# Two-layer trunk: dilated attention, short convolution, chunk mixing, product-key expert retrieval

A Trainium2 kernel in raw Bass, and a series of changes to it. Each change is traced through the code, then its result is given.

Each of two layers normalises 288 tokens, runs attention, a convolution and a chunk-mixing branch, and then a product-key retrieval that adds 288 columns of gathered expert rows to the outputs. In the retrieval, PE computes queries and scores, ACT copies them to SBUF, DVE picks the top 16 per head in ten parts, and Pool gathers rows into the thirteen slots of `ring`. DVE's `dots` and ACT's `weigh` turn two columns at a time into weighted diagonals in a 16-slot `diag`, which PE multiplies with the rows. One large `arena` is reused by attention views, weight chunks and gather slots. Counting semaphores such as `qf_done`, `score_ps`, `idx_done`, `gate_done` and `v_used` order the engines.

## The inputs

The reference program's inputs, by name, type and shape:

~~~text
x_prompt: float32 [1, 256, 1024]
x_sample: float32 [8, 4, 1024]
cache_a_kv_w128: float32 [2, 8, 128, 2, 2, 64]
cache_a_kv_w512: float32 [2, 8, 512, 2, 2, 64]
cache_a_kv_w2048: float32 [2, 8, 2048, 2, 2, 64]
state_b_conv: float32 [2, 8, 2, 320]
rel_bias: float32 [32, 6]
norm_mix: float32 [2, 1024]
w_in: float32 [2, 1024, 2752]
q_norm: float32 [2, 64]
k_norm: float32 [2, 64]
conv_w: float32 [2, 3, 320]
c_v_norm: float32 [2, 5, 64]
c_ws: float32 [2, 5, 128, 128]
c_bs: float32 [2, 5, 128]
w_out: float32 [2, 1024, 1024]
norm_ffn: float32 [2, 1024]
peer_wq: float32 [2, 1024, 2048]
peer_k1: float32 [2, 128, 128]
peer_k2: float32 [2, 128, 128]
peer_u: float32 [2, 16384, 1024]
peer_v: float32 [2, 16384, 1024]
~~~

## The kernel

This version passes the check below. Parts that the changes do not touch are left out, as marked.

~~~python
from contextlib import ExitStack
import numpy as np
import concourse.bass as bass
from concourse import mybir
F32 = mybir.dt.float32
U32 = mybir.dt.uint32
ACT = mybir.ActivationFunctionType
ALU = mybir.AluOpType
AX = mybir.AxisListType
P = 128
D = 1024
DEPTH = 2
SEQ = 256
NB, NT = 8, 4
NS = NB * NT
TOKENS = SEQ + NS
TILES = 3
ROWS = (P, P, NS)
T0 = (0, P, 2 * P)
HD = 64
GROUPS = ((128, 1), (512, 4), (2048, 16))
NG = len(GROUPS)
HEADS = 2 * NG
AW = HEADS * HD
BW = (D - AW) // 2
CW = D - AW - BW
CH = CW // HD
IN_COLS = 3 * AW + 3 * BW + 2 * CW
KCH = D // P
TOK_W = 352
TOK = AW + CW
W_SLOT = KCH * TOK_W
PAIR = 2 * P
OUTS = ("A0", "A1", "B0", "B1", "q0", "q1", "q2", "k0", "k1", "k2", "AS", "BS", "xb0", "gc0", "xb1", "gc1",
        "T1", "T2", "u1", "u2", "mx0", "mx1", "gb0", "gb1")
BY_DVE = ("gc0", "gc1", "T2", "mx0", "mx1")
BY_ACT = tuple(n for n in OUTS if n not in BY_DVE or n == "T2")
CHUNKS = (("A", ("A0", "A1")), ("B", ("B0", "B1")), (0, ("q0", "q1")), (1, ("q2", "k0")), (2, ("k1", "k2")),
          ("A", ("AS",)), ("B", ("BS",)), (3, ("xb0", "gc0")), (4, ("xb1", "gc1")), (5, ("T1", "T2")),
          (6, ("u1", "u2")), (7, ("gb0", "gb1")))
N_IN, N_OUT, N_Q = len(CHUNKS), 4, 8
N_W = N_IN + N_OUT + 2
CHUNK_OF = {name: c for c, (_, names) in enumerate(CHUNKS) for name in names}
IN_DONE = [OUTS.index(names[-1]) + 1 for _, names in CHUNKS]
N_BUCKETS = 32
REL_MAX = 2048
NEG = -1e30
EPS = 1e-6
SCALE = HD ** -0.5
PH = 8
NK = 128
NE = NK * NK
TOP = 16
PICKS = PH * TOP
GROUP = 2
COLS = 2 * PICKS + PICKS // 4
GROUPS_A_LAYER = COLS // GROUP
TILE_END = (2 * PICKS // 2 // GROUP, 2 * PICKS // GROUP, COLS // GROUP)
PARTS = ((0, 0, 1), (0, 1, 1), (0, 2, 2), (0, 4, 2), (0, 6, 2), (1, 0, 2), (1, 2, 2), (1, 4, 2), (1, 6, 2), (2, 0, 2))
NP = len(PARTS)
COL0 = (0, 16, 32, 64, 96, 128, 160, 192, 224, 256)
PART_AT = {c: p for p, c in enumerate(COL0)}
TOP_AFTER = (None, None, 1, 10, 20, 31, 43, 55, 71, 83)
MERGE_AFTER = (None, None, 3, 12, 23, 34, 46, 58, 74, 86)
PICK_AFTER = (None, None, 5, 16, 26, 38, 50, 62, 78, 90)
GATE_AFTER = (None, 0, 6, 18, 29, 41, 53, 65, 81, 93)
COPY_AFTER = (None, None, None, None, None, 18, 20, 30, 42, 54)
QUERY_AT = {1: (4, 0), 3: (4, 1), 5: (5, 0), 7: (5, 1), 9: (6, 0), 11: (6, 1), 13: (7, 0), 15: (7, 1)}
XN_GROUP = 58
PITCH = 384
LOW = -3.0e38
SLOTS = 13
SLOT_ORDER = (0, 1, 8, 9, 10, 7, 2, 3, 4, 5, 6, 11, 12)
FIRST_WRING, FIRST_QF = 9, 11
NOT_BEFORE = {4: 14, 5: 22, 6: 30, 11: 42, 12: 42}
BEFORE_W = 24
def slot_table():
    slot, before, use, count, last = [], [], [], [0] * SLOTS, [None] * SLOTS
    at = 0
    for n in range(COLS):
        while True:
            j = SLOT_ORDER[at % SLOTS]
            at += 1
            if n < NOT_BEFORE.get(j, 0):
                continue
            if FIRST_WRING <= j < FIRST_QF and n >= COLS - BEFORE_W:
                continue
            break
        slot.append(j)
        before.append(last[j])
        count[j] += 1
        use.append(count[j])
        last[j] = n
    return slot, before, use, count, max(last[FIRST_WRING:FIRST_QF])
SLOT_OF, BEFORE, USE, USES, LAST_WRING = slot_table()
# ... lines 96 to 101 left out
def shape_constants():
    prompt = np.zeros((N_BUCKETS + 1, NG, PITCH), np.float32)
    for g, (win, dil) in enumerate(GROUPS):
        for u in range(PITCH - 1):
            d = 255 - u
            if 0 <= d <= win and d % dil == 0:
# ... lines 108 to 141 left out
    sixteen = np.tile(np.arange(TOP, dtype=np.float32), (P, 1))
# ... lines 143 to 146 left out
def trunk(nc, io):
    ctx = ExitStack()
    with ctx:
        def sb(name, shape, dt=F32):
            return ctx.enter_context(nc.sbuf_tensor(name, shape, dt))
        def sem(name):
            return ctx.enter_context(nc.semaphore(name))
        xr = sb("xr", [P, KCH, TOKENS])
        xn = sb("xn", [P, TILES, D])
        xt = sb("xt", [P, KCH, TOKENS])
        yt = sb("yt", [P, KCH, TOKENS])
# ... lines 158 to 164 left out
        junk = sb("junk", [P, D])
        arena = sb("arena", [P, 16384])
        qf = sb("qf", [P, 16, TOKENS])
        scores = sb("scores", [P, 16 * NK])
        cand = sb("cand", [P, 16 * NK])
        diag = sb("diag", [P, 16, P])
        gains = sb("gains", [P, DEPTH, 2 * KCH + 2])
        gcv = sb("gcv", [P, DEPTH, CW])
        cwt = sb("cwt", [P, DEPTH, 3, 3])
        brow = sb("brow", [CH, DEPTH, P])
# ... lines 175 to 180 left out
        eps = sb("eps", [P, 1])
        hcv = sb("hcv", [P, TILES, CH])
        crt = sb("crt", [P, 3, 2 + 2 * NB])
        nmax = sb("nmax", [P, HEADS])
# ... lines 185 to 204 left out
        hid = sb("hid", [P, COLS])
        act = sb("act", [P, COLS])
        weight = sb("weight", [P, COLS])
        flat_yt = yt[:, :, :].rearrange("p k n -> p (k n)")
        flat_w = wring[:, :, :].rearrange("p s n -> p (s n)")
        flat_qf = qf[:, :, :].rearrange("p a n -> p (a n)")
        flat_xn = xn[:, :, :].rearrange("p i n -> p (i n)")
        flat_diag = diag[:, :, :].rearrange("p s n -> p (s n)")
        ring = [arena[:, 2 * D * j:2 * D * (j + 1)] for j in range(8)]
        ring += [flat_yt[:, 0:2 * D], flat_w[:, 0:2 * D], flat_w[:, 2 * D:4 * D], flat_qf[:, 0:2 * D], flat_qf[:, 2 * D:4 * D]]
        at = 0
        def take(n):
            nonlocal at
            at += n
            return arena[:, at - n:at]
        raw = take(6 * TOKENS).rearrange("p (j n) -> p j n", j=6)
        sqb = take(6 * TOKENS).rearrange("p (j n) -> p j n", j=6)
        tok = take(TILES * TOK).rearrange("p (i n) -> p i n", i=TILES)
        qt = take(NG * TOKENS).rearrange("p (g n) -> p g n", g=NG)
        kt = take(NG * TOKENS).rearrange("p (g n) -> p g n", g=NG)
        lgp = take(2 * HEADS * 2 * P).rearrange("p (a h n) -> p a h n", a=2, h=HEADS)
        lgs = take(HEADS * (P + NS)).rearrange("p (h n) -> p h n", h=HEADS)
        zt = take(3 * (SEQ + 2)).rearrange("p (c n) -> p c n", c=3)
        zs = take(3 * NB * 6).rearrange("p (c b t) -> p c b t", c=3, b=NB)
        xbt = take(3 * TOKENS).rearrange("p (c n) -> p c n", c=3)
        gt = take(3 * TOKENS).rearrange("p (c n) -> p c n", c=3)
        gu = take(3 * TOKENS).rearrange("p (c n) -> p c n", c=3)
        lgt = take(HEADS * NS).rearrange("p (h n) -> p h n", h=HEADS)
        pts = take(HEADS * NS).rearrange("p (h n) -> p h n", h=HEADS)
        pte = take(HEADS * NS).rearrange("p (h n) -> p h n", h=HEADS)
        pnew = take(NG * NS).rearrange("p (g n) -> p g n", g=NG)
        acc = xbt
        sqv = lgp[:, 0, :, :].rearrange("p h n -> p (h n)")[:, 0:TILES * CW].rearrange("p (i n) -> p i n", i=TILES)
        kc = flat_qf[:, 0:4 * 9 * P].rearrange("p (s c n) -> p s c n", s=4, c=9)
        vc_low = arena[:, 0:3 * 9 * P].rearrange("p (s c n) -> p s c n", s=3, c=9)
        vc = [vc_low[:, b] for b in range(3)] + [cand[:, 0:9 * P].rearrange("p (c n) -> p c n", c=9)] + [kc[:, b] for b in range(4)]
        kq = cand[:, 0:NT * AW].rearrange("p (t n) -> p t n", t=NT)
        qbs = [scores[:, 0:NT * AW].rearrange("p (t n) -> p t n", t=NT), flat_xn[:, 0:NT * AW].rearrange("p (t n) -> p t n", t=NT)]
        pt1 = flat_xn[:, NT * AW:NT * AW + 12 * P].rearrange("p (s n) -> p s n", s=12)
        pt0 = flat_diag[:, 0:6 * P].rearrange("p (s n) -> p s n", s=6)
        kvn = flat_diag[0:NS, 6 * P:12 * P].rearrange("p (k n) -> p k n", k=2)
        qrow = flat_diag[0:NS, 12 * P:15 * P]
        wide = arena[:, 0:HEADS * PITCH].rearrange("p (h n) -> p h n", h=HEADS)
        cprompt = flat_qf[0:N_BUCKETS + 1, 0:NG * PITCH].rearrange("p (g n) -> p g n", g=NG)
        csample = flat_qf[0:N_BUCKETS + 1, 1200:1200 + NG * NT * (P + NS)].rearrange("p (g t n) -> p g t n", g=NG, t=NT)
        cturn = flat_qf[0:N_BUCKETS + 1, 3200:3200 + NT * NS]
        cother = flat_qf[0:NS, 3400:3400 + P + NS]
        relw = cand[0:N_BUCKETS + 1, 0:HEADS * P].rearrange("p (h n) -> p h n", h=HEADS)
        relt = cand[0:N_BUCKETS + 1, 1024:1024 + HEADS * P].rearrange("p (h n) -> p h n", h=HEADS)
        bank = [ctx.enter_context(nc.psum_tensor(f"bank{i}", [P, 512], F32)) for i in range(8)]
        lg_ps = {1: (((0, 2), bank[4][:, 0:512]), ((1, 3), bank[5][:, 0:512]), ((4,), bank[6][:, 0:256]), ((5,), bank[7][:, 0:256])),
                 0: (((0, 2, 4), bank[3][:, 0:384]), ((1, 3, 5), bank[4][:, 0:384]))}
        new_ps = [bank[b][0:NS, 0:NG * NS].rearrange("p (h n) -> p h n", h=NG) for b in (7, 3)]
        old_ps = [bank[b][0:NS, 0:3 * P].rearrange("p (h n) -> p h n", h=3) for b in (7, 3)]
        prob_banks = {1: (bank[5], bank[6], bank[7]), 0: (bank[3], bank[4])}
        ya_bank = {1: bank[6], 0: bank[5]}
        pts_ps = bank[6][:, 0:HEADS * NS].rearrange("p (h n) -> p h n", h=HEADS)
        pte_ps = bank[6][:, 256:256 + HEADS * NS].rearrange("p (h n) -> p h n", h=HEADS)
        pnew_sum = bank[7][:, 0:NG * NS].rearrange("p (g n) -> p g n", g=NG)
        pv_sum = bank[3][:, 0:NG * NS * 2].rearrange("p (g h n) -> p g h n", g=NG, h=2)
        ms_of = (3, 4, 5, 3, 4, 5)
        score_bank = (6, 7, 6, 7, 6, 0, 1, 2, 3, 7)
        skew = nc.dram_tensor("skew", (HEADS, P, PITCH), F32, kind="Internal").ap()
        qrows = nc.dram_tensor("qrows", (NS, AW), F32, kind="Internal").ap()
        x_loaded, const_loaded, wss_clear, small_loaded = sem("x_loaded"), sem("const_loaded"), sem("wss_clear"), sem("small_loaded")
        mask_loaded, mix_ready = sem("mask_loaded"), sem("mix_ready")
        rel_ready, bias_ps, bias_wide, bias_sample = sem("rel_ready"), sem("bias_ps"), sem("bias_wide"), sem("bias_sample")
        skew_written, toep_loaded = sem("skew_written"), sem("toep_loaded")
        w_loaded = [sem("w_loaded0"), sem("w_loaded1")]
# ... lines 274 to 294 left out
        N_ROWS = 2 + NG * NT + 2 + 1
        ident = ident2[:, 0, :]
        def tile_of(group):
            return 0 if group < TILE_END[0] else 1 if group < TILE_END[1] else 2
        def region(p):
            _, h0, heads = PARTS[p]
            return 2 * NK * h0, 2 * NK * (h0 + heads)
        def cols_of(i):
            return slice(T0[i], T0[i] + ROWS[i])
        def ms_bank(i):
            return bank[(2, 0, 7)[i]]
        def wq_home(chunk):
            return ring[chunk] if chunk < N_Q - 1 else flat_xn[:, D:3 * D]
        def out_bank(name):
            return bank[OUTS.index(name) % 3]
        def by_act(l, name):
            return len(BY_ACT) * l + BY_ACT.index(name) + 1
        def by_dve(l, name):
            return len(BY_DVE) * l + BY_DVE.index(name) + 1
        block = ctx.enter_context(nc.Block())
        @block.sync
        def _(sp):
# ... lines 317 to 326 left out
            def load_w(l, c):
# ... lines 328 to 337 left out
                sp.dma_start(dst, src).then_inc(w_loaded[c % 2], 16)
            def load_q(l, chunk):
                sp.dma_start(wq_home(chunk), io["peer_wq"][l, chunk]).then_inc(wq_loaded[chunk - 2], 16)
            load_w(0, 0)
            load_w(0, 1)
# ... lines 343 to 350 left out
            for l in range(DEPTH):
# ... lines 352 to 365 left out
                load_q(l, 7)
            for i in range(TILES):
                sp.wait_ge(x_done, 3 * (DEPTH - 1) + i + 1)
                if i < 2:
# ... lines 370 to 376 left out
        def _(pool):
            pool.wait_ge(bias_wide, 1)
            pool.dma_start(skew.rearrange("h p n -> p h n"), wide[:, :, :]).then_inc(skew_written, 16)
            for l in range(DEPTH):
                pool.dma_start(wmt[:, l, :, :], io["mix_cols"][l]).then_inc(mask_loaded, 16)
# ... lines 382 to 387 left out
            pool.dma_start(toep[:, :, :], bass.AP(tensor=skew.tensor, offset=P - 1,
                                                  ap=[[PITCH - 1, P], [P * PITCH, HEADS], [1, 2 * P]])).then_inc(toep_loaded, 16)
            def load_k(l, b):
                pool.dma_start(kc[:, b % 4], io["cache_rows"][l, b, 0]).then_inc(k_in[b % 4], 16)
            def load_v(l, b):
                pool.dma_start(vc[b], io["cache_rows"][l, b, 1]).then_inc(v_in[b], 16)
            def load_q(b):
                pool.dma_start(qbs[b % 2], qrows.rearrange("(b t) n -> b t n", t=NT)[b].partition_broadcast(P)).then_inc(q_in[b % 2], 16)
            for l in range(0, DEPTH):
# ... lines 397 to 442 left out
                for n in range(COLS):
                    j = SLOT_OF[n]
                    if n in PART_AT:
                        pool.wait_ge(idx_done, NP * l + PART_AT[n] + 1)
                    if BEFORE[n] is not None:
                        pool.wait_ge(v_used, COLS * l + BEFORE[n] + 1)
                    elif j == FIRST_WRING:
# ... lines 450 to 452 left out
                    elif j == FIRST_QF:
                        pool.wait_ge(score_ps, NP * (l + 1))
                    pool.indirect_dma_start(
                        out=ring[j], out_offset=None, in_=io["peer_uv"],
                        in_offset=bass.IndirectOffsetOnAxis(ap=idx[:, n:n + 1], axis=0)).then_inc(row_in[j], 16)
        @block.scalar
        def _(a):
            for h in range(HEADS):
                a.wait_ge(bias_ps, h + 1)
                last = a.activation(wide[:, h, :], bank[h][:, 0:PITCH], ACT.Copy)
            last.then_inc(bias_wide, 1)
            a.wait_ge(x_loaded, 16)
            def norm_square(l, i):
                a.activation(xt[:, :, cols_of(i)], xr[:, :, cols_of(i)], ACT.Square).then_inc(sq_done, 1)
            def norm_root(l, i):
                a.wait_ge(ms_ps, 3 * l + i + 1)
                a.activation(rs[:, cols_of(i)], ms_bank(i)[:, 0:ROWS[i]], ACT.Sqrt, bias=eps[:, 0:1]).then_inc(root_done, 1)
            def y_copy(l, i):
                b0 = 4 + 2 * (i % 2)
                a.wait_ge(v_used, COLS * l + GROUP * TILE_END[i])
                for half in range(2):
                    last = a.activation(xn[0:ROWS[i], i, 512 * half:512 * half + 512], bank[b0 + half][0:ROWS[i], :], ACT.Copy)
                last.then_inc(x_done, 1)
# ... lines 476 to 496 left out
            def cv_squares(l, tiles):
                a.drain()
                for i in tiles:
                    last = a.activation(sqv[0:ROWS[i], i, :], tok[0:ROWS[i], i, AW:TOK], ACT.Square)
                last.then_inc(cv_sq, 1)
            def cv_sqrt(l, n, tiles):
                a.wait_ge(cv_mean, 2 * l + n)
                r = ROWS[tiles[0]]
                a.activation(hcv[0:r, tiles[0]:tiles[-1] + 1, :], hcv[0:r, tiles[0]:tiles[-1] + 1, :], ACT.Sqrt).then_inc(cv_root, 1)
# ... lines 506 to 511 left out
            def qk_sqrt(l, j):
                a.wait_ge(qms_ps, 6 * l + j + 1)
                a.activation(sqb[:, j, :], bank[ms_of[j]][:, 0:TOKENS], ACT.Sqrt, bias=eps[:, 0:1]).then_inc(qk_root, 1)
            def col_out(l, name, dst, func=ACT.Copy):
                w = dst.shape[0]
                a.wait_ge(in_ps, len(OUTS) * l + OUTS.index(name) + 1)
                a.activation(dst, out_bank(name)[0:w, 0:TOKENS], func).then_inc(took_a, 1)
# ... lines 519 to 543 left out
            def h_square(l, j):
                a.wait_ge(h_done, 8 * l + j + 1)
                a.activation(xt[:, j, :], xr[:, j, :], ACT.Square).then_inc(hsq_done, 1)
            def xn_copy(l, i):
# ... lines 548 to 551 left out
                last.then_inc(xn_done, 1)
            def qf_copy(l, chunk, j):
                a.wait_ge(qf_ps, 16 * l + 2 * chunk + j + 1)
                a.activation(qf[:, 2 * chunk + j, :], bank[2 * (chunk % 2) + j][:, 0:TOKENS], ACT.Copy).then_inc(qf_done, 1)
            def weigh(l, b):
                c0, c1 = GROUP * b, GROUP * b + GROUP
                w = P if tile_of(b) < 2 else NS
                mask = ident2[:, 0 if tile_of(b) < 2 else 1, 0:w]
                if c0 in PART_AT:
                    a.wait_ge(gate_done, NP * l + PART_AT[c0] + 1)
                a.wait_ge(dot_done, GROUPS_A_LAYER * l + b + 1)
                a.activation(act[:, c0:c1], hid[:, c0:c1], ACT.Gelu_apprx_tanh)
                a.drain()
                for n in range(c0, c1):
                    a.activation(weight[:, n:n + 1], act[:, n:n + 1], ACT.Copy, scale=gate[:, n:n + 1])
                a.drain()
                if c1 > 16:
                    a.wait_ge(v_used, COLS * l + c1 - 16)
                for n in range(c0, c1):
                    a.activation(diag[:, n % 16, 0:w], mask, ACT.Copy, scale=weight[:, n:n + 1]).then_inc(diag_done, 1)
            def score_copy(l, p):
                a.wait_ge(score_ps, NP * l + p + 1)
                if p >= 5:
                    a.wait_ge(idx_done, NP * l + p - 3)
                c0, c1 = region(p)
                a.activation(scores[:, c0:c1], bank[score_bank[p]][:, 0:c1 - c0], ACT.Copy).then_inc(score_done, 1)
            def gate_exp(l, p):
                a.wait_ge(pick_done, NP * l + p + 1)
                _, h0, heads = PARTS[p]
                a.activation(ts[:, h0:h0 + heads, :], ts[:, h0:h0 + heads, :], ACT.Exp).then_inc(gexp_done, 1)
            for l in range(0, DEPTH):
                if l == 0:
                    for i in range(TILES):
                        norm_square(l, i)
                    for i in range(TILES):
                        norm_root(l, i)
                    a.wait_ge(skew_written, 16)
# ... lines 589 to 623 left out
                shift(l, 1)
                exps(l, 0, 2 * P, P, lgp[:, 1])
                col_out(l, "xb1", xbt[:, 1, :])
                shift(l, 2)
                a.wait_ge(in_ps, len(OUTS) * l + OUTS.index("T1") + 1)
                a.activation(xbt[0:64, 2, :], out_bank("T1")[0:64, 0:TOKENS], ACT.Copy)
                a.activation(gu[64:128, 0, :], out_bank("T1")[64:128, 0:TOKENS], ACT.Gelu_apprx_tanh).then_inc(took_a, 1)
                exps(l, 1, P, P, lgp[:, 0])
                prob_copy(l, 0, 1)
                a.wait_ge(in_ps, len(OUTS) * l + OUTS.index("T2") + 1)
# ... lines 634 to 644 left out
                exps(l, 2, P + NS, NS, lgs)
                shift(l, 6)
                a.wait_ge(probt_ps, 3 * l + 3)
                a.activation(pts[:, :, :], pts_ps, ACT.Copy)
                a.activation(pte[0:NS, :, :], pte_ps[0:NS], ACT.Copy).then_inc(probt_done, 1)
                a.wait_ge(pnew_ps, l + 1)
                a.activation(pnew[:, :, :], pnew_sum, ACT.Copy).then_inc(pnew_done, 1)
                for j in range(KCH):
                    h_square(l, j)
                    if j == 3:
                        shift(l, 7)
                a.wait_ge(hms_ps, l + 1)
                a.activation(rs[:, :], bank[3][:, 0:TOKENS], ACT.Sqrt, bias=eps[:, 0:1]).then_inc(hroot_done, 1)
                qf_copy(l, 0, 0)
                qf_copy(l, 0, 1)
                score_copy(l, 0)
                xn_copy(l, 0)
                qf_copy(l, 1, 0)
                qf_copy(l, 1, 1)
                score_copy(l, 1)
                qf_copy(l, 2, 0)
                qf_copy(l, 2, 1)
                gate_exp(l, 0)
                qf_copy(l, 3, 0)
                qf_copy(l, 3, 1)
                score_copy(l, 2)
                gate_exp(l, 1)
                for b in range(GROUPS_A_LAYER):
                    weigh(l, b)
                    if b in QUERY_AT:
                        chunk, j = QUERY_AT[b]
                        qf_copy(l, chunk, j)
                    if b == 8:
                        score_copy(l, 3)
                    if b == 16:
                        score_copy(l, 4)
                    for p in range(5, NP):
                        if b == COPY_AFTER[p]:
                            score_copy(l, p)
                    for p in range(2, NP):
                        if b == PICK_AFTER[p]:
                            gate_exp(l, p)
                    if b == XN_GROUP + 1:
                        xn_copy(l, 1)
                        xn_copy(l, 2)
                    for i in range(2):
                        if b == TILE_END[i] + 2:
                            y_copy(l, i)
                        if b == TILE_END[i] + 5 and l + 1 < DEPTH:
                            xs_copy(l + 1, i)
                        if b == TILE_END[i] + 9 and l + 1 < DEPTH:
                            norm_root(l + 1, i)
            y_copy(DEPTH - 1, 2)
        @block.vector
        def _(v):
            v.memset(relb[N_BUCKETS:N_BUCKETS + 1, :], 1.0)
            v.memset(wss[:, :, :, :], 0.0).then_inc(wss_clear, 1)
            v.memset(eps[:, :], EPS)
            v.memset(layer0[:, :], 0.0)
            v.drain()
            v.wait_ge(const_loaded, 16 * 8)
            v.tensor_copy(pick_head[:, :, :], ident[0:CH, 0:CH].unsqueeze(2).broadcast_to([CH, CH, HD]))
            v.tensor_copy(relw, relb[:, :].unsqueeze(2).broadcast_to([N_BUCKETS + 1, HEADS, P]))
            v.tensor_tensor(relt, relb[:, :].unsqueeze(2).broadcast_to([N_BUCKETS + 1, HEADS, P]),
                            cturn.unsqueeze(1).broadcast_to([N_BUCKETS + 1, HEADS, P]), ALU.mult).then_inc(rel_ready, 1)
            v.wait_ge(bias_ps, HEADS + 1)
# ... lines 711 to 724 left out
            def cv_means(l, n, tiles):
                v.wait_ge(cv_sq, 2 * l + n)
                for i in tiles:
                    v.tensor_reduce(hcv[0:ROWS[i], i, :], sqv[0:ROWS[i], i, :].rearrange("p (h d) -> p h d", d=HD), AX.X, ALU.add)
                v.drain()
                h = hcv[0:ROWS[tiles[0]], tiles[0]:tiles[-1] + 1, :]
# ... lines 731 to 763 left out
            def read_logits(l, q):
                n = P * (q + 1)
                for heads, b in lg_ps[q]:
                    k = len(heads)
                    hs = slice(heads[0], heads[-1] + 1, 2)
                    v.scalar_tensor_tensor(out=lgp[:, q, hs, 0:n], in0=b.rearrange("p (h n) -> p h n", h=k),
                                           scalar=SCALE, in1=toep[:, hs, 2 * P - n:2 * P], op0=ALU.mult, op1=ALU.add)
            def softmax_max(l, slot, n, rows, logits):
# ... lines 772 to 803 left out
            def conv_taps(l):
                v.drain()
                for j in range(3):
                    for ch in range(3):
                        w = 128 if ch < 2 else 64
                        tap = cwt[0:w, l, ch, j:j + 1]
                        for src, dst in ((zt[0:w, ch, j:j + SEQ], acc[0:w, ch, 0:SEQ]),
                                         (zs[0:w, ch, :, j:j + NT], acc[0:w, ch, SEQ:TOKENS].rearrange("p (b t) -> p b t", b=NB))):
                            if j == 0:
                                v.tensor_scalar(dst, src, tap, None, ALU.mult)
                            else:
                                v.scalar_tensor_tensor(out=dst, in0=src, scalar=tap, in1=dst, op0=ALU.mult, op1=ALU.add)
# ... lines 816 to 835 left out
            def route_top(l, p):
                sc, ca, js, _, _, heads = part_views(p)
                s3, c3 = (t.rearrange("p (j n) -> p j n", n=NK) for t in (sc, ca))
                top_, topi_ = top[:, js, :], topi[:, js, :]
                v.drain()
                v.wait_ge(score_done, NP * l + p + 1)
                for j in range(2 * heads):
                    v.max(top_[:, j, 0:8], s3[:, j, :])
                v.drain()
                for j in range(2 * heads):
                    v.max_index(topi_[:, j, 0:8], top_[:, j, 0:8], s3[:, j, :])
                    v.match_replace(c3[:, j, :], top_[:, j, 0:8], s3[:, j, :], LOW)
                v.drain()
                for j in range(2 * heads):
                    v.max(top_[:, j, 8:16], c3[:, j, :])
                v.drain()
            def route_merge(l, p):
                sc, ca, js, hs, _, heads = part_views(p)
                c3 = ca.rearrange("p (j n) -> p j n", n=NK)
                top_, topi_, topf_, ts_, ti_ = top[:, js, :], topi[:, js, :], topf[:, js, :], ts[:, hs, :], ti[:, hs, :]
                for j in range(2 * heads):
                    v.max_index(topi_[:, j, 8:16], top_[:, j, 8:16], c3[:, j, :])
                v.drain()
                v.tensor_copy(topf_, topi_)
                t4 = top_.rearrange("p (h s) k -> p h s k", s=2)
                pair = ca.rearrange("p (h a b) -> p h a b", h=heads, a=TOP)
                for h in range(heads):
                    v.tensor_tensor(pair[:, h], t4[:, h, 0, :].unsqueeze(2).broadcast_to([P, TOP, TOP]),
                                    t4[:, h, 1, :].unsqueeze(1).broadcast_to([P, TOP, TOP]), ALU.add)
                v.drain()
                p3, q3 = (t.rearrange("p (h n) -> p h n", h=heads) for t in (ca, sc))
                for h in range(heads):
                    v.max(ts_[:, h, 0:8], p3[:, h, :])
                v.drain()
                for h in range(heads):
                    v.max_index(ti_[:, h, 0:8], ts_[:, h, 0:8], p3[:, h, :])
                    v.match_replace(q3[:, h, :], ts_[:, h, 0:8], p3[:, h, :], LOW)
                v.drain()
                for h in range(heads):
                    v.max(ts_[:, h, 8:16], q3[:, h, :])
                v.drain()
            def route_pick(l, p):
                sc, ca, js, hs, ps, heads = part_views(p)
                q3 = sc.rearrange("p (h n) -> p h n", h=heads)
                topf_, ts_, ti_ = topf[:, js, :], ts[:, hs, :], ti[:, hs, :]
                for h in range(heads):
                    v.max_index(ti_[:, h, 8:16], ts_[:, h, 8:16], q3[:, h, :])
                v.tensor_copy(gmax[:, 0:heads], ts_[:, :, 0])
                v.drain()
                v.tensor_tensor(ts_, ts_, gmax[:, 0:heads].unsqueeze(2).broadcast_to([P, heads, TOP]), ALU.subtract).then_inc(pick_done, 1)
                tif = ti_.rearrange("p h k -> p (h k)")
                v.tensor_scalar(tab[:, 0, ps], tif, 4, None, ALU.logical_shift_right)
                v.tensor_scalar(tab[:, 1, ps], tif, 15, None, ALU.bitwise_and)
                v.drain()
                v.tensor_copy(tabf[:, :, ps], tab[:, :, ps])
                v.drain()
                f4 = topf_.rearrange("p (h s) k -> p h s k", s=2)
                for key, buf in ((0, sc), (1, ca)):
                    v.tensor_tensor(buf.rearrange("p (n a) -> p n a", a=TOP), sixteen[:, :].unsqueeze(1).broadcast_to([P, heads * TOP, TOP]),
                                    tabf[:, key, ps].unsqueeze(2).broadcast_to([P, heads * TOP, TOP]), ALU.is_equal)
                v.drain()
                for key, buf in ((0, sc), (1, ca)):
                    hot = buf.rearrange("p (h k a) -> p h k a", h=heads, k=TOP)
                    for h in range(heads):
                        v.tensor_tensor(hot[:, h], hot[:, h], f4[:, h, key, :].unsqueeze(1).broadcast_to([P, TOP, TOP]), ALU.mult)
                v.drain()
                for key, buf in ((0, sc), (1, ca)):
                    v.tensor_reduce(pos[:, key, ps], buf.rearrange("p (n a) -> p n a", a=TOP), AX.X, ALU.add)
                v.drain()
                v.scalar_tensor_tensor(out=eidx[:, ps], in0=pos[:, 0, ps], scalar=float(NK), in1=pos[:, 1, ps],
                                       op0=ALU.mult, op1=ALU.add)
                v.drain()
                v.tensor_scalar(idx[:, COL0[p]:COL0[p] + heads * TOP], eidx[:, ps], layer0[:, :], None, ALU.add).then_inc(idx_done, 1)
            def route_gate(l, p):
                _, _, _, hs, _, heads = part_views(p)
                ts_ = ts[:, hs, :]
                v.wait_ge(gexp_done, NP * l + p + 1)
                v.tensor_reduce(gsum[:, 0:heads], ts_, AX.X, ALU.add)
                v.drain()
                v.reciprocal(gsum[:, 0:heads], gsum[:, 0:heads])
                v.drain()
                v.tensor_tensor(gate[:, COL0[p]:COL0[p] + heads * TOP].rearrange("p (h k) -> p h k", h=heads), ts_,
                                gsum[:, 0:heads].unsqueeze(2).broadcast_to([P, heads, TOP]), ALU.mult).then_inc(gate_done, 1)
            def dots(l, b):
                i = tile_of(b)
                for n in range(GROUP * b, GROUP * b + GROUP):
                    j = SLOT_OF[n]
                    v.wait_ge(row_in[j], 16 * (USES[j] * l + USE[n]))
# ... lines 924 to 927 left out
            for l in range(0, DEPTH):
                if l == 0:
                    for i in range(TILES):
                        norm_apply(l, i)
                else:
# ... lines 933 to 956 left out
                read_logits(l, 1)
                softmax_max(l, 0, 2 * P, P, lgp[:, 1])
                conv_in(l, 0, "gc0")
                key_dots(l, 2)
                softmax_share(l, 0, 2 * P, P, lgp[:, 1])
                conv_in(l, 1, "gc1")
                v.wait_ge(logit_ps, 4 * l + 3)
                read_logits(l, 0)
                softmax_max(l, 1, P, P, lgp[:, 0])
                key_dots(l, 3)
                softmax_share(l, 1, P, P, lgp[:, 0])
                conv_in(l, 2, "T2")
                key_dots(l, 4)
# ... lines 970 to 974 left out
                v.wait_ge(took_a, by_act(l, "u2"))
                for i in range(TILES):
                    mixed(l, i)
                v.wait_ge(logit_ps, 4 * l + 4)
# ... lines 979 to 982 left out
                conv_taps(l)
                conv_keep(l)
                softmax_share(l, 2, P + NS, NS, lgs)
                v.wait_ge(took_a, by_act(l, "gb1"))
                v.tensor_tensor(yt[:, 3:5, :], acc[:, 0:2, :], gt[:, 0:2, :], ALU.mult)
                v.tensor_tensor(yt[0:64, 5, :], acc[0:64, 2, :], gt[0:64, 2, :], ALU.mult).then_inc(yb_done, 1)
                v.wait_ge(pnew_done, l + 1)
                v.wait_ge(pv_done, l + 1)
                for h in range(2):
                    r = slice(64 * h, 64 * h + 64)
                    last = v.tensor_tensor(yt[r, 0:3, SEQ:TOKENS], pv_sum[r, :, h, :], pnew[r, :, :], ALU.add)
                last.then_inc(yas_done, 1)
                for j in range(KCH):
                    v.wait_ge(h_ps, 8 * l + j + 1)
                    v.tensor_tensor(xr[:, j, :], bank[j % 3][:, 0:TOKENS], xr[:, j, :], ALU.add).then_inc(h_done, 1)
                v.wait_ge(hroot_done, l + 1)
                v.reciprocal(rs[:, :], rs[:, :])
                v.drain()
                for k in range(KCH):
                    v.scalar_tensor_tensor(out=xt[:, k, :], in0=xr[:, k, :], scalar=gains[:, l, KCH + k:KCH + k + 1], in1=rs[:, :],
                                           op0=ALU.mult, op1=ALU.mult).then_inc(ht_done, 1)
                route_top(l, 0)
                route_merge(l, 0)
                route_pick(l, 0)
                route_top(l, 1)
                route_gate(l, 0)
                route_merge(l, 1)
                route_pick(l, 1)
                v.wait_ge(xn_done, 3 * l + 1)
                for b in range(GROUPS_A_LAYER):
                    if b == TILE_END[0]:
                        v.wait_ge(xn_done, 3 * l + 3)
                    dots(l, b)
                    for p in range(1, NP):
                        if b == TOP_AFTER[p]:
                            route_top(l, p)
                        if b == MERGE_AFTER[p]:
                            route_merge(l, p)
                        if b == PICK_AFTER[p]:
                            route_pick(l, p)
                        if b == GATE_AFTER[p]:
                            route_gate(l, p)
                    for i in range(2):
                        if b == TILE_END[i] + 11 and l + 1 < DEPTH:
                            norm_apply(l + 1, i)
                v.tensor_scalar(layer0[:, :], layer0[:, :], float(NE), None, ALU.add)
        @block.tensor
        def _(pe):
            pe.wait_ge(rel_ready, 1)
            for h in range(HEADS):
                pe.matmul(bank[h][:, 0:PITCH], relw[:, h, :], cprompt[:, h // 2, :], start=True, stop=True).then_inc(bias_ps, 1)
            for h in range(HEADS):
                o = bank[6 + h // 3][0:NS, (h % 3) * 160:(h % 3) * 160 + 160]
                for t in range(NT):
# ... lines 1037 to 1108 left out
            def turn_probs(l, slot, q):
                pe.wait_ge(prob_done, 3 * l + slot + 1)
                for h in range(HEADS):
                    for kb in range(q + 1):
                        j = h * (q + 1) + kb
                        last = pe.transpose(prob_banks[q][j // 4][:, (j % 4) * P:(j % 4 + 1) * P], lgp[:, q, h, kb * P:kb * P + P], ident)
                last.then_inc(probt_ps, 1)
            def values(l, slot, q):
# ... lines 1117 to 1140 left out
            def score(l, p):
                o = bank[score_bank[p]]
                i, h0, heads = PARTS[p]
                if i == 2:
                    for q in range(4):
                        for j in range(4):
                            last = pe.matmul(o[NS * q:NS * q + NS, j * P:(j + 1) * P], qf[:, 4 * q + j, SEQ:TOKENS], ktt[:, l, j % 2, :],
                                             start=True, stop=True)
                else:
                    for j in range(2 * heads):
                        last = pe.matmul(o[:, j * P:(j + 1) * P], qf[:, 2 * h0 + j, cols_of(i)], ktt[:, l, j % 2, :],
                                         start=True, stop=True)
                last.then_inc(score_ps, 1)
            def queries(l, chunk, j, ks=range(KCH)):
                if chunk < 2:
                    w = wring[:, chunk, 0:KCH * PAIR].rearrange("p (k n) -> p k n", k=KCH)
                    pe.wait_ge(w_loaded[chunk], 16 * N_W // 2 * (l + 1))
                else:
                    w = wq_home(chunk).rearrange("p (k n) -> p k n", k=KCH)
                    pe.wait_ge(wq_loaded[chunk - 2], 16 * (l + 1))
                    pe.wait_ge(qf_done, 16 * l + 2 * (chunk - 2) + j + 1)
                for k in ks:
                    if chunk == 0 and j == 0:
                        pe.wait_ge(ht_done, 8 * l + k + 1)
                    last = pe.matmul(bank[2 * (chunk % 2) + j][:, 0:TOKENS], w[:, k, j * P:j * P + P], xt[:, k, :],
                                     start=(k == 0), stop=(k == KCH - 1))
                if k == KCH - 1:
                    last.then_inc(qf_ps, 1)
# ... lines 1169 to 1191 left out
            for l in range(0, DEPTH):
                if l == 0:
                    for i in range(TILES):
                        norm_mean(l, i)
                    pe.wait_ge(xt_done, 3)
# ... lines 1197 to 1291 left out
                queries(l, 0, 1)
                token_rows(l, 0)
                pe.wait_ge(qf_done, 16 * l + 2)
                score(l, 0)
                queries(l, 1, 0)
                queries(l, 1, 1)
                pe.wait_ge(xn_done, 3 * l + 1)
                open_y(l, 0)
                pe.wait_ge(qf_done, 16 * l + 4)
                score(l, 1)
                queries(l, 2, 0)
                queries(l, 2, 1)
                queries(l, 3, 0)
                queries(l, 3, 1)
                pe.wait_ge(qf_done, 16 * l + 8)
                pe.wait_ge(score_done, NP * l + 1)
                score(l, 2)
                for n in range(COLS):
                    i = tile_of(n // GROUP)
                    end = (n + 1) % GROUP == 0 and (n + 1) // GROUP in TILE_END
                    add_rows(l, n, i, end)
                    b = n // GROUP
                    if n % GROUP and b in QUERY_AT:
                        queries(l, *QUERY_AT[b], range(KCH // 2, KCH))
                    elif n % GROUP and b + 1 in QUERY_AT:
                        queries(l, *QUERY_AT[b + 1], range(0, KCH // 2))
                    if n == GROUP * 9 - 1:
                        pe.wait_ge(qf_done, 16 * l + 12)
                        pe.wait_ge(score_done, NP * l + 2)
                        score(l, 3)
                    if n == GROUP * 17 - 1:
                        pe.wait_ge(qf_done, 16 * l + 16)
                        pe.wait_ge(score_done, NP * l + 3)
                        score(l, 4)
                        for p in range(5, NP - 1):
                            score(l, p)
                    if n == GROUP * 18 - 1:
                        pe.wait_ge(score_done, NP * l + 4)
                        score(l, NP - 1)
                    if n == GROUP * XN_GROUP:
                        pe.wait_ge(score_done, NP * (l + 1))
                        token_rows(l, 1)
                        token_rows(l, 2)
                    if end:
                        if i == 0:
                            pe.wait_ge(xn_done, 3 * l + 3)
                        if i < 2:
                            open_y(l, i + 1)
                    if l + 1 < DEPTH:
                        for i in range(2):
                            if n == GROUP * (TILE_END[i] + 4):
                                turn_x(l + 1, i)
                            if n == GROUP * (TILE_END[i] + 8):
                                norm_mean(l + 1, i)
_INS = ("cache_a_kv_w128", "cache_a_kv_w512", "cache_a_kv_w2048", "rel_bias", "c_v_norm", "c_bs")
_OUTS = (("y_prompt", (1, SEQ, D)), ("y_sample", (NB, NT, D)),
         ("kvs128", (DEPTH, NB, 128, 2, 2, HD)), ("kvs512", (DEPTH, NB, 512, 2, 2, HD)), ("kvs2048", (DEPTH, NB, 2048, 2, 2, HD)),
         ("k_cols", (DEPTH, P, NG, SEQ)), ("v_rows", (DEPTH, SEQ, AW)), ("conv_rows", (DEPTH, BW, 2 + 2 * NB)),
         ("chunk_v", (DEPTH, NB, NT, CH, HD)))
def laid_out(inputs):
    def by_chunk(w, n):
        w = w.reshape(DEPTH, KCH, P, n, -1).transpose(0, 3, 2, 1, 4)
        return np.ascontiguousarray(w).reshape(DEPTH, n, P, -1)
    def columns(g):
        return g.reshape(DEPTH, KCH, P).transpose(0, 2, 1)
# ... lines 1357 to 1362 left out
    w = inputs["w_in"]
    q, k, v, xb, gb, gc, u, cv = np.split(w, np.cumsum([AW, AW, AW, BW, BW, BW, CW]), axis=2)
    arrays["w_tok"] = by_chunk(np.concatenate([v, cv], axis=2), 2)
    cols = [q, k]
# ... lines 1367 to 1397 left out
def kernel(**inputs):
# ... lines 1399 to 1402 left out
    io = {name: nc.dram_tensor(name, a.shape, F32, kind="ExternalInput").ap() for name, a in arrays.items()}
    for name, shape in _OUTS:
        io[name] = nc.dram_tensor(name, shape, F32, kind="ExternalOutput").ap()
# ... lines 1406 to 1409 left out
~~~

## The check

Each version is built for the chip and then run in the instruction-level simulator with its race detector on. The run must end, and the outputs must be finite and agree with the reference within bounds. A version can fail by a data race (a PSUM bank conflict among them), a semaphore race, a deadlock, NaN or inf, wrong values, a read of memory that it has not written, or a refusal by the build. The simulator fills memory that was never written with NaN and refuses most reads of bytes that still belong to an earlier tile.

## Change 1, to the kernel above

~~~diff
--- before.py
+++ after.py
@@ -60,11 +60,12 @@
 NP = len(PARTS)
 COL0 = (0, 16, 32, 64, 96, 128, 160, 192, 224, 256)
 PART_AT = {c: p for p, c in enumerate(COL0)}
-TOP_AFTER = (None, None, 1, 10, 20, 31, 43, 55, 71, 83)
-MERGE_AFTER = (None, None, 3, 12, 23, 34, 46, 58, 74, 86)
-PICK_AFTER = (None, None, 5, 16, 26, 38, 50, 62, 78, 90)
-GATE_AFTER = (None, 0, 6, 18, 29, 41, 53, 65, 81, 93)
-COPY_AFTER = (None, None, None, None, None, 18, 20, 30, 42, 54)
+TOP_AFTER = (None, None, 3, 12, 21, 31, 43, 55, 71, 83)
+MERGE_AFTER = (None, 0, 5, 14, 23, 34, 46, 58, 74, 86)
+PICK_AFTER = (None, 1, 7, 17, 26, 38, 50, 62, 78, 90)
+GATE_AFTER = (None, 3, 9, 19, 29, 41, 53, 65, 81, 93)
+COPY_AFTER = (None, None, None, 11, 19, 21, 22, 30, 42, 54)
+COPY_LAG = 2
 QUERY_AT = {1: (4, 0), 3: (4, 1), 5: (5, 0), 7: (5, 1), 9: (6, 0), 11: (6, 1), 13: (7, 0), 15: (7, 1)}
 XN_GROUP = 58
 PITCH = 384
@@ -668,20 +669,15 @@
                 qf_copy(l, 3, 0)
                 qf_copy(l, 3, 1)
                 score_copy(l, 2)
-                gate_exp(l, 1)
                 for b in range(GROUPS_A_LAYER):
                     weigh(l, b)
-                    if b in QUERY_AT:
-                        chunk, j = QUERY_AT[b]
+                    if b - COPY_LAG in QUERY_AT:
+                        chunk, j = QUERY_AT[b - COPY_LAG]
                         qf_copy(l, chunk, j)
-                    if b == 8:
-                        score_copy(l, 3)
-                    if b == 16:
-                        score_copy(l, 4)
-                    for p in range(5, NP):
+                    for p in range(3, NP):
                         if b == COPY_AFTER[p]:
                             score_copy(l, p)
-                    for p in range(2, NP):
+                    for p in range(1, NP):
                         if b == PICK_AFTER[p]:
                             gate_exp(l, p)
                     if b == XN_GROUP + 1:
@@ -1006,8 +1002,6 @@
                 route_pick(l, 0)
                 route_top(l, 1)
                 route_gate(l, 0)
-                route_merge(l, 1)
-                route_pick(l, 1)
                 v.wait_ge(xn_done, 3 * l + 1)
                 for b in range(GROUPS_A_LAYER):
                     if b == TILE_END[0]:
@@ -1315,7 +1309,7 @@
                         queries(l, *QUERY_AT[b], range(KCH // 2, KCH))
                     elif n % GROUP and b + 1 in QUERY_AT:
                         queries(l, *QUERY_AT[b + 1], range(0, KCH // 2))
-                    if n == GROUP * 9 - 1:
+                    if n == GROUP * 11 - 1:
                         pe.wait_ge(qf_done, 16 * l + 12)
                         pe.wait_ge(score_done, NP * l + 2)
                         score(l, 3)
@@ -1325,7 +1319,7 @@
                         score(l, 4)
                         for p in range(5, NP - 1):
                             score(l, p)
-                    if n == GROUP * 18 - 1:
+                    if n == GROUP * 20 - 1:
                         pe.wait_ge(score_done, NP * l + 4)
                         score(l, NP - 1)
                     if n == GROUP * XN_GROUP:
~~~

This moves `route_merge` and `route_pick` of part 1 into the column loop, delays each `qf_copy` in the loop by two groups, and shifts the routing, copy and score points. Two things are to be checked: whether `score(l, 4)`'s wait on `qf_done` is met by copies that need no later PE column, and whether part 1's `idx_done` and `gate_done` arrive without waiting on columns that need them.

`COPY_LAG = 2` puts the sixteenth copy, (7, 1), keyed at 15 in `QUERY_AT`, after `weigh(l, 17)`. Its `qf_ps` count comes from the product that PE finishes at column 31. `weigh(l, 17)` has `c1` = 36 and asks `v_used` for 20 columns, and its rows 34 and 35 reuse the slots of columns 24 and 25. On the way ACT stops at `score_copy(l, 3)` after group 11. `score(l, 3)` serves it at column 21, and the twelfth copy which that score needs is made after group 9. At column 33 PE waits on nothing that needs a later PE column.

Part 1 owns columns 16 to 31. DVE runs `route_merge(l, 1)` after `dots(l, 0)` and `route_pick(l, 1)` after `dots(l, 1)`, so the second `pick_done` and `idx_done` rest on columns 0 to 3. ACT's `gate_exp(l, 1)` follows `weigh(l, 1)`, and `route_gate(l, 1)` follows `dots(l, 3)`, whose highest column is 7. Pool's wait at column 16 and ACT's wait in `weigh(l, 8)` are both met by columns below 16.

Verdict: it passes the check.

Result: the version passed the check.

## Change 2, on top of change 1

~~~diff
--- before.py
+++ after.py
@@ -1002,6 +1002,8 @@
                 route_pick(l, 0)
                 route_top(l, 1)
                 route_gate(l, 0)
+                route_merge(l, 1)
+                route_pick(l, 1)
                 v.wait_ge(xn_done, 3 * l + 1)
                 for b in range(GROUPS_A_LAYER):
                     if b == TILE_END[0]:
@@ -1309,11 +1311,11 @@
                         queries(l, *QUERY_AT[b], range(KCH // 2, KCH))
                     elif n % GROUP and b + 1 in QUERY_AT:
                         queries(l, *QUERY_AT[b + 1], range(0, KCH // 2))
-                    if n == GROUP * 11 - 1:
+                    if n == GROUP * 9 - 1:
                         pe.wait_ge(qf_done, 16 * l + 12)
                         pe.wait_ge(score_done, NP * l + 2)
                         score(l, 3)
-                    if n == GROUP * 17 - 1:
+                    if n == GROUP * 19 - 1:
                         pe.wait_ge(qf_done, 16 * l + 16)
                         pe.wait_ge(score_done, NP * l + 3)
                         score(l, 4)
~~~

This puts `route_merge(l, 1)` and `route_pick(l, 1)` before the column loop, and moves `score(l, 3)` to column 17 and `score(l, 4)` to column 37. Two things are to be checked: whether `score(l, 3)`'s `qf_done` wait can be met while PE stands at column 17, and whether each part is merged and picked once a layer, so that `pick_done` and `idx_done` match their thresholds.

At column 17 PE asks for `qf_done` of `16 * l + 12`. The twelfth copy is (5, 1), keyed at 7 and made after `weigh(l, 9)`. Its product is finished at column 15, that `weigh` asks `v_used` for 4 columns, and rows 18 and 19 reuse the slots of columns 9 and 10. This wait can be met.

`MERGE_AFTER` and `PICK_AFTER` still hold 0 and 1 for part 1, so the loop merges and picks it a second time. In layer 0, `pick_done` reaches 2 before the loop. After `dots(l, 1)`, `route_pick(l, 1)` runs again and its subtract rewrites `ts` for head 1. ACT's `gate_exp(l, 1)` follows `weigh(l, 1)`, whose `dot_done` wait covers DVE only through `dots(l, 1)`. Its own wait for `pick_done` 2 was met by the first pick. The `Exp` on `ts` and the second subtract are unordered: a data race.

The surplus `idx_done` would also release Pool's wait for part 2, but that wait stands at column 32, long after group 1.

Verdict: it fails with a data race.

Result: the version failed with a data race.

~~~text
RaceCondition: Single-core race (core 0)
READ(ts) without proper synchronization with prior op WRITE(ts) which is DVE instruction #256, but this READ is only synchronized with DVE instructions through #253.
Prior Instruction I-6198 : DVE TensorTensor out=[dt.float32@ts_set+16:[[128, 128], [1, 16]]] in=[dt.float32@ts_set+16:[[128, 128], [1, 16]], dt.float32@gmax_set:[[4, 128], [1, 1], [0, 16]]] op=AluOpType.subtract  update:S[pick_done]++1
Current Instruction I-2853 : ACT Activation wait:S[pick_done]>=2 out=[dt.float32@ts_set+16:[[128, 128], [1, 16]]] in=[dt.float32@ts_set+16:[[128, 128], [1, 16]], 0, 1, 0] func=ActivationFunctionType.Exp  update:S[gexp_done]++1
~~~

## Change 3, on top of change 1

~~~diff
--- before.py
+++ after.py
@@ -245,7 +245,7 @@
         pt0 = flat_diag[:, 0:6 * P].rearrange("p (s n) -> p s n", s=6)
         kvn = flat_diag[0:NS, 6 * P:12 * P].rearrange("p (k n) -> p k n", k=2)
         qrow = flat_diag[0:NS, 12 * P:15 * P]
-        wide = arena[:, 0:HEADS * PITCH].rearrange("p (h n) -> p h n", h=HEADS)
+        wide = lgp[:, :, :, :].rearrange("p a h n -> p (a h n)")[:, 0:HEADS * PITCH].rearrange("p (h n) -> p h n", h=HEADS)
         cprompt = flat_qf[0:N_BUCKETS + 1, 0:NG * PITCH].rearrange("p (g n) -> p g n", g=NG)
         csample = flat_qf[0:N_BUCKETS + 1, 1200:1200 + NG * NT * (P + NS)].rearrange("p (g t n) -> p g t n", g=NG, t=NT)
         cturn = flat_qf[0:N_BUCKETS + 1, 3200:3200 + NT * NS]
@@ -1313,7 +1313,7 @@
                         pe.wait_ge(qf_done, 16 * l + 12)
                         pe.wait_ge(score_done, NP * l + 2)
                         score(l, 3)
-                    if n == GROUP * 17 - 1:
+                    if n == GROUP * 19 - 1:
                         pe.wait_ge(qf_done, 16 * l + 16)
                         pe.wait_ge(score_done, NP * l + 3)
                         score(l, 4)
~~~

This places `wide` over `lgp` instead of the start of `arena`, and moves `score(l, 4)` and the scores issued with it from column 33 to column 37. Two things are to be checked: whether nothing writes `lgp` or `sqv` before the `skew` DMA has read `wide`, and whether `score_copy(l, 4)` after group 19 waits only on PE work that can finish before it.

ACT fills `wide`, and Pool's `skew` DMA reads it and adds 16 to `skew_written`. The Trainium skill page "DMA: Bandwidth & Descriptors" states that only the full 16 means that all data has landed. `wide` takes 6 × 384 = 2304 of the 3072 columns of `lgp`, and `sqv` is the first 960 of them. Above `a.wait_ge(skew_written, 16)` ACT writes only `wide`, `xt` and `rs`; its work on `sqv` and `lgp` belongs to the layer body below. DVE writes `lgp` in `read_logits`, from products of q and k outputs that `BY_ACT` hands to ACT below that wait, and from `toep`, itself read back from `skew`. `ring[3]` and `ring[4]` cover these columns too, but a weight chunk or row put there before attention had finished with `lgp` would be overwritten, so those loads come later still. No write to these columns precedes the DMA's read.

`score_copy(l, 4)` follows `weigh(l, 19)` and wants the fifth `score_ps`. PE issues that score after column 37, whose diagonal `weigh(l, 18)` made. Its `qf_done` of 16 comes from the copy after group 17, and its `score_done` of 3 from copies before the loop. PE reaches the score while ACT waits.

Verdict: it passes the check.

Result: the version passed the check.

## Change 4, on top of change 3

~~~diff
--- before.py
+++ after.py
@@ -245,7 +245,7 @@
         pt0 = flat_diag[:, 0:6 * P].rearrange("p (s n) -> p s n", s=6)
         kvn = flat_diag[0:NS, 6 * P:12 * P].rearrange("p (k n) -> p k n", k=2)
         qrow = flat_diag[0:NS, 12 * P:15 * P]
-        wide = lgp[:, :, :, :].rearrange("p a h n -> p (a h n)")[:, 0:HEADS * PITCH].rearrange("p (h n) -> p h n", h=HEADS)
+        wide = arena[:, 0:HEADS * PITCH].rearrange("p (h n) -> p h n", h=HEADS)
         cprompt = flat_qf[0:N_BUCKETS + 1, 0:NG * PITCH].rearrange("p (g n) -> p g n", g=NG)
         csample = flat_qf[0:N_BUCKETS + 1, 1200:1200 + NG * NT * (P + NS)].rearrange("p (g t n) -> p g t n", g=NG, t=NT)
         cturn = flat_qf[0:N_BUCKETS + 1, 3200:3200 + NT * NS]
~~~

This places `wide` at the start of `arena` instead of over `lgp`, and leaves the score schedule as it was. Two things are to be checked: whether every compute write to `raw` and `sqb`, which share those columns, comes after `skew_written`, and whether every Pool load into `vc_low` there comes after the `skew` DMA has read `wide`.

`wide` spans arena columns 0 to 2303: all 1728 of `raw` and the first 576 of `sqb`. The q and k outputs that fill `raw` are in `BY_ACT`, and `qk_sqrt`, which writes `sqb`, is ACT's too. Above `a.wait_ge(skew_written, 16)` ACT writes `wide`, `xt` and `rs`, of which only `wide` lies in these columns. The PSUM page of the Trainium skill states that ACT's queue is strict FIFO, so the layer body's writes start only behind that wait. DVE's work on `sqb` consumes `raw` or `qk_root` and follows them.

`vc_low` is `arena[:, 0:3 * 9 * P]`, 3456 columns, exactly `raw` plus `sqb`. The version it starts from already shares those columns. The cached values are multiplied by probabilities made from q, so a load made before `raw` was filled would be overwritten; each `load_v` there stands behind the readers of `raw` and `sqb`. Those readers consume what ACT wrote below the `skew_written` wait, so the DMA's read of `wide` precedes the loads through that chain.

Verdict: it passes the check.

Result: the version passed the check.
